# A change to a kernel

A Trainium2 kernel in raw Bass. Each change is traced through the code before it is run; then its result is given, and at the end why.

## The inputs

From the reference program:

~~~python
D_MODEL = 1024
BATCH = 1
SEQ = 256
DEPTH = 1
D_MIX = D_MODEL
D_CONV = D_MIX // 2
D_RET = D_MIX - D_CONV
N_RET_HEADS = 4
RET_HEAD_DIM = D_RET // N_RET_HEADS
CONV_WIDTH = 31
CHUNK = 128
D_FF = ((8 * D_MODEL // 3 + 255) // 256) * 256
D_PLE = 256
ROPE_BASE = 10000.0
EPS = 1e-6
D_IN = 2 * D_CONV + 4 * D_RET
GRID_W = 64
MEM_LEN = 256
HG_HEADS = 8
HG_DIM = 128
HG_WIDTH = HG_HEADS * HG_DIM
HG_CHUNK = 64
NA_HEADS = 8
NA_DIM = 64
NA_WIDTH = NA_HEADS * NA_DIM
NA_KH = 8
NA_KW = 16
CA_HEADS = 4
CA_DIM = 128
CA_WIDTH = CA_HEADS * CA_DIM
N_BRANCH = 3
D_FF_2 = 2816
CONV_W = 3
F_FLOOR = 1e-12
MASK_NEG = -1e30
IN_SIZES = (HG_WIDTH,) * 5 + (NA_WIDTH,) * 3 + (CA_WIDTH,) + (D_MODEL,) * N_BRANCH
IN_COLS = sum(IN_SIZES)
_drawn_inputs = setup_inputs
def setup_inputs(seed=0):
    out = dict(first_inputs(seed))
    for name, value in second_inputs(seed + 1).items():
        if name != "x":
            out[name + "_2"] = value
    return out
def setup_inputs(seed=0):
    import zlib
    import numpy as np
    out = dict(_drawn_inputs(seed))
    spreads = {}
    factors = {'mix_pre_norm': 4.206,
     'conv_dw_b': 4.367,
     'conv_ln_w': 7.924,
     'conv_ln_b': 8.0,
     'mix_post_norm': 7.139,
     'ffn_pre_norm': 7.204,
     'ffn_post_norm': 8.0,
     'ple_post_norm': 27.666,
     'norm_mix_2': 8.0,
     'hg_gnorm_2': 8.0,
     'na_rpb_2': 33.574,
     'mem_norm_2': 21.428,
     'norm_ffn_2': 19.438,
     'conv_b_2': 39.753,
     'norm_final_2': 21.562}
    for name, (base, spread) in spreads.items():
        noise = np.random.default_rng([zlib.crc32(name.encode()), seed]).standard_normal(out[name].shape)
        drawn = base * np.exp(spread * noise) if base else spread * noise
        out[name] = __import__('jax').numpy.asarray(drawn.astype(out[name].dtype))
    for name, factor in factors.items():
        out[name] = (out[name] * factor).astype(out[name].dtype)
    return out
~~~

## The kernel

This version passes the check below. Parts that the changes do not touch are left out, as marked.

~~~python
from contextlib import ExitStack
import numpy as np
import concourse.bass as bass
from concourse import mybir
P = 128
D = 1024
S = 256
KT = D // P
DC = 512
DFF = 2816
FT = DFF // P
CW = 31
# ... lines 13 to 20 left out
RET = 4
# ... lines 22 to 26 left out
PJ = 3
# ... lines 28 to 65 left out
        before = [m for m in RING if m < n and b in filled_banks(m) + read_banks(m)]
# ... lines 67 to 114 left out
CONST = {"ident": 0, "m512": P, "m128": 2 * P, "eye": 3 * P, "mask": 3 * P + 32}
# ... lines 116 to 129 left out
def program(nc, x_tok, mem_tok, pt, wstream, wproj, vecs, gains, consts, rope_tab, decay_tab, rpb, out, toep, uconv):
    ctx = ExitStack()
    with ctx:
        def sb(name, shape):
            return ctx.enter_context(nc.sbuf_tensor(name, [P] + shape, F32))
        def sem(name):
            return ctx.enter_context(nc.semaphore(name))
# ... lines 137 to 145 left out
            return nc.alloc_sbuf_tensor_at(name, [P] + shape, dt, offset=offset)
        w_hi = place("w_hi", [UNITS, UB, P], R32)
        w_lo = place("w_lo", [UNITS, UB, P], R32)
        h_both = place("h", [KT, 2, S], R32)
        h = h_both[:].rearrange("p k b s -> p b k s")
        arena = (top[0] + 127) // 128 * 128
        top[0] = arena + 1024 * ARENA_KIB
        raw = place("raw", [RAW, 16, P])
        x = place("x", [2, D])
        y = place("y", [KT, S])
        sq = place("sq", [KT, S])
        vec = place("vec", [NVEC])
        con = place("con", [NCONST])
        rstd = place("rstd", [2 * S])
        std = place("std", [S])
        sums = place("sums", [3, len(TOKEN_NORMS)])
        eps = place("eps", [1])
        spare = place("spare", [16])
        gate_tmp = place("gate_tmp", [2, 2, S])
        prod_tmp = place("prod_tmp", [2, S])
        mem_k = place("mem_k", [CA, S])
        mem_v = place("mem_v", [2, DC])
        lb = place("lb", [6, 16])
        soft = place("soft", [2, 3, 2])
        def at(kib, name, *shape, dt=F32):
            assert 1024 * kib + 4 * np.prod(shape) <= 1024 * ARENA_KIB, name
            return place(name, list(shape), dt, offset=arena + int(1024 * kib))
        conv_in = at(0, "conv_in", 4, CW + 1 + S)
        conv_y = at(5, "conv_y", 4, S)
        q_raw = at(9, "q_raw", RET, S)
        k_raw = at(13, "k_raw", RET, S)
        v_ret = at(17, "v_ret", 2, DC)
        g_ret = at(21, "g_ret", RET, S)
        o_ret = at(25, "o_ret", RET, S)
        s_ret = at(29, "s_ret", RET, 384)
        ret_inv = at(29, "ret_inv", RET, S)
        decay = at(35, "decay", RET, 384)
        rope_a = at(41, "rope_a", RET, S)
        rope_b = at(45, "rope_b", RET, S)
        rope = at(49, "rope", 2, S)
        mem_n = at(51, "mem_n", 2, KT, S, dt=R32)
        u4 = at(67, "u4", len(PACKED) * 4, UW)
        w_conv = at(76, "w_conv", len(PACKED), 4 * PACKS, 32)
        mem = at(25, "mem", 2, D)
        mix = at(35, "mix", 2, KT, S, dt=R32)
        ff = at(0, "ff", 2, FT, S, dt=R32)
        w_ple = at(9, "w_ple", 2, D)
        p_in = at(17, "p_in", 2, S)
        ple_p = at(75, "ple_p", 2, D)
        gain = {name: at(kib, "gain_" + name, D)
                for name, kib in (("mix_pre", 41), ("mem", 45), ("mix_post", 67), ("ffn_pre", 71), ("ffn_post", 44), ("ple_post", 67), ("mix2", 71),
                                  ("ffn2", 80), ("final", 72))}
        f_fb = at(0, "f_fb", 2 * HG, S)
        f_f, f_b = f_fb[:, 0:HG], f_fb[:, HG:]
        k_fb = at(16, "k_fb", 2, HG, S)
        q_bf = at(32, "q_bf", 2, HG, S)
        k_f, k_b, q_b, q_f = k_fb[:, 0], k_fb[:, 1], q_bf[:, 0], q_bf[:, 1]
        v_hg = at(48, "v_hg", 2, D)
        st_hg = at(56, "st_hg", HG, 4 * P)
        k_mix = [gate_tmp[:].rearrange("p a b s -> p (a b) s"),
                 at(80, "k_mix", 4, S)[:]]
        v_na = at(72, "v_na", 2, DC)
        q_ca = at(76, "q_ca", CA, S)
        toep_t = at(0, "toep_t", NA, 6 * 64)
        st_near = prod_tmp[:].rearrange("p a (n c) -> p (a n) c", c=32)
        o_hg = at(16, "o_hg", HG, S)
        hg_sq = at(24, "hg_sq", HG, S)
        merged = at(24, "merged", KT, S)
        o_hg_s = at(32, "o_hg_s", 2, HG, S, dt=R32)
        merged_s = at(32, "merged_s", 2, KT, S, dt=R32)
        probs = at(48, "probs", 2, 2 * S)
# ... lines 217 to 219 left out
        ksum = sq
        gate_hg = sq
# ... lines 222 to 224 left out
        q_tok = sq[:].rearrange("p a s -> p (a s)").rearrange("p (t d) -> p t d", t=2)
        squares = gate_tmp[:].rearrange("p a b s -> p (a b s)")
        ring = ctx.enter_context(nc.psum_tensor("ring", [P, PJ + 1, 2, S], F32))
        pj = [ring[:, i] for i in range(PJ)]
        st = ring[:, PJ].rearrange("p a s -> p (a s)")
        acc = ctx.enter_context(nc.psum_tensor("acc", [P, 2, D], F32))
        acc4 = acc[:].rearrange("p t (b a s) -> p (t b) a s", b=2, a=2)
        sc = [acc[:, i // 2, 512 * (i % 2):512 * (i % 2) + 512] for i in range(4)]
# ... lines 233 to 245 left out
        mix_hi = sem("mix_hi")
        mix_ready = sem("mix_ready")
        ret_full = sem("ret_full")
        ret_squares = sem("ret_squares")
        ret_stat = sem("ret_stat")
        ret_root = sem("ret_root")
        f_hi = sem("f_hi")
        up_full = sem("up_full")
        summed = sem("summed")
        acc_done = sem("acc_done")
        mean_ready = sem("mean_ready")
        dev_ready = sem("dev_ready")
        e_ready = sem("e_ready")
        t_full = sem("t_full")
        t_turned = sem("t_turned")
        t_hi = sem("t_hi")
        proj_done = sem("proj_done")
        hg_hi = sem("hg_hi")
        hg_split = sem("hg_split")
        att_ready = sem("att_ready")
        merge_full = sem("merge_full")
        merge_hi = sem("merge_hi")
        freed = {"act": sem("freed_act"), "dve": sem("freed_dve")}
        gate_done = sem("gate_done")
        sq_ready = sem("sq_ready")
        stat_done = sem("stat_done")
        root_done = sem("root_done")
        eps_ready = sem("eps_ready")
        stat_read = sem("stat_read")
        x_ready = sem("x_ready")
        pad_ready = sem("pad_ready")
        conv_ready = sem("conv_ready")
        conv_stored = sem("conv_stored")
# ... lines 279 to 284 stand in the diff
        s_ready = sem("s_ready")
        o_copied = sem("o_copied")
        lb_exp = sem("lb_exp")
        lb_ready = sem("lb_ready")
        ff_ready = sem("ff_ready")
        gates_ready = sem("gates_ready")
        level_ready = sem("level_ready")
        st_diag = sem("st_diag")
        st_mask = sem("st_mask")
        st_far = sem("st_far")
        st_cross = sem("st_cross")
        hg_squares = sem("hg_squares")
        hg_stat = sem("hg_stat")
        hg_root = sem("hg_root")
        hg_inv = sem("hg_inv")
        hg_spread = sem("hg_spread")
        hg_out = sem("hg_out")
        toep_zero = sem("toep_zero")
        toep_row = sem("toep_row")
        toep_load = sem("toep_load")
        toep_sel = sem("toep_sel")
        zero_ready = sem("zero_ready")
        logits_ready = sem("logits_ready")
        exp_ready = sem("exp_ready")
        p_ready = sem("p_ready")
        turned = sem("turned")
        pt_ready = sem("pt_ready")
        scored = sem("scored")
        pv_done = sem("pv_done")
        o_att = sem("o_att")
        merge_ready = sem("merge_ready")
        up_lin = sem("up_lin")
        up_conv = sem("up_conv")
        gelu_done = sem("gelu_done")
        dve_chain = sem("dve_chain")
# ... lines 320 to 326 left out
        def mat(name, i=0):
            c = CONST[name] + i * P
            return con[:, c:c + P]
# ... lines 330 to 364 left out
        SC_RET, SC_RO = 0, RET
        SC_LEVEL = 2 * RET
# ... lines 367 to 371 left out
        def level_bank(i):
            return sc[(i + 1) % 4]
# ... lines 374 to 392 left out
        def _(sp):
# ... lines 394 to 400 left out
            for n in range(NSLOTS):
# ... lines 402 to 426 left out
                if n == 8:
                    sp.wait_ge(pad_ready, 2)
                    sp.wait_ge(freed["dve"], freed_count(fi("conv", 3), "dve"))
                    rows = bass.AP(tensor=uconv.tensor, offset=uconv.offset,
                                   ap=[[CW + 1 + S, P], [P * (CW + 1 + S), len(PACKED)], [1, CW + 1 + S]])
                    sp.dma_start(rows, conv_in[:, PACKED[0]:PACKED[0] + len(PACKED)]).then_inc(conv_stored, 16)
                if n == 9:
                    sp.wait_ge(conv_stored, 16)
                    for a in range(TAPS):
                        rows = bass.AP(tensor=uconv.tensor, offset=uconv.offset + a,
                                       ap=[[CW + 1 + S, 32], [32 * (CW + 1 + S), len(PACKED) * 4], [1, UW]])
                        sp.dma_start(u4[32 * a:32 * a + 32], rows).then_inc(conv_loaded, 16)
                if n == FIRST_BLOCK[fi("wout")] // 16 + 2:
                    sp.wait_ge(sc_done, SC_RO + RET)
# ... lines 441 to 464 left out
        def _(pool):
            chain = [0]
            def link(ins):
                chain[0] += 1
                ins.then_inc(pool_chain, 1)
                return chain[0]
# ... lines 471 to 480 left out
            for i in range(len(PACKED)):
# ... lines 482 to 484 left out
                nc.gpsimd.tensor_tensor(w_conv[:, i], eye, taps, ALU.mult).then_inc(w_conv_ready, 1)
# ... lines 486 to 495 left out
            for half in range(2):
# ... lines 497 to 500 left out
                a = link(nc.gpsimd.affine_select(out=lo, in_=lo, compare_op=ALU.is_ge, fill=-1e30, base=55,
# ... lines 502 to 509 left out
        def _(act):
            A = nc.scalar.activation
# ... lines 512 to 521 left out
            def mean_square(name, tt, src, spare_out):
                n = NORM[name, tt]
                A(spare_out, src, ACT.Square, scale=1.0 / 32.0, accum_out=sums[:, 0, n:n + 1]).then_inc(mean_ready, 1)
            def deviation(name, tt):
                n = NORM[name, tt]
                act.wait_ge(mean_ready, n + 1)
                A(sums[:, 1, n:n + 1], sums[:, 0, n:n + 1], ACT.Sqrt, bias=eps[:, 0:1]).then_inc(dev_ready, 1)
# ... lines 529 to 541 left out
            def root(name, n=S):
# ... lines 543 to 545 left out
                A(std[:, 0:n], st[:, 0:n], ACT.Sqrt, bias=eps[:, 0:1]).then_inc(root_done, 1)
            def prime(func):
                prime.count += 1
                A(spare[:, prime.count:prime.count + 1], spare[:, 0:1], func)
# ... lines 550 to 565 left out
            def copy_fill(name, j, dst, func=None, view=None):
# ... lines 567 to 570 left out
                else:
                    A(dst, src, func).then_inc(freed["act"], 1)
            act.wait_ge(eps_ready, 2)
            prime(ACT.Sqrt)
# ... lines 575 to 588 left out
            act.wait_ge(load_params, 32)
            for j in range(4):
                wait_fill("conv", j)
                wait_gate_slot(act, "conv", j)
                A(gate_tmp[:, gate_slot("conv", j), 0], bank("conv", j)[:, 1], ACT.Sigmoid).then_inc(gate_done, 1)
            act.wait_ge(lb_exp, 1)
            A(lb[:, 1], lb[:, 0], ACT.Exp).then_inc(lb_exp, 1)
            for j in range(2):
                copy_fill("qk", j, q_raw[:, 2 * j:2 * j + 2])
            for j in range(2):
                copy_fill("qk", 2 + j, k_raw[:, 2 * j:2 * j + 2])
            for i, t in enumerate(PACKED):
                act.wait_ge(packed_conv, i + 1)
                A(conv_y[:, t], sc[t][:, 0:S], ACT.Identity, bias=col("dw_b", t)).then_inc(packed_out, 1)
            prime(ACT.Sqrt)
            for j in range(2):
                copy_fill("v", j, v_ret[:, :, 256 * j:256 * j + 256])
                turned_hi("mem", 2 * j)
                turned_hi("mem", 2 * j + 1)
            act.wait_ge(conv_ready, 2)
            A(sq[:, 0:4], conv_y[:], ACT.Square).then_inc(sq_ready, 1)
            root("ln_var")
            copy_fill("g", 0, g_ret[:, 0:2], ACT.Silu)
            act.wait_ge(conv_ready, 3)
            for j in range(4):
                A(conv_y[:, j], conv_y[:, j], ACT.Silu, bias=col("ln_b", j), scale=col("ln_w", j)).then_inc(mix_full, 1)
            act.wait_ge(s_ready, RET)
            for g in range(2):
                act.wait_ge(mix_full, 2 * g + 2)
                nc.scalar.copy(mix[:, 0, 2 * g:2 * g + 2], conv_y[:, 2 * g:2 * g + 2]).then_inc(mix_hi, 1)
            copy_fill("g", 1, g_ret[:, 2:4], ACT.Silu)
            prime(ACT.Sqrt)
            for hd in range(RET):
# ... lines 622 to 633 stand in the diff
            def proj_out(k):
                act.wait_ge(proj_done, k + 1)
                nc.scalar.copy(ple_p[:, k // 2, 512 * (k % 2):512 * (k % 2) + 512], flat(bank("proj", k))
                               ).then_inc(freed["act"], 1)
            feed(end_unit("wout"))
            sum_squares("wout", "mix_post", 0)
            feed_next("wout", 1)
            x_squares("wout", "ffn_pre", 0)
            sum_squares("wout", "mix_post", 1)
            proj_out(0)
            turned_hi("wout", 0)
            turned_hi("wout", 1)
            x_squares("wout", "ffn_pre", 1)
            proj_out(1)
            feed_next("wout", 2)
            proj_out(2)
            turned_hi("wout", 2)
            turned_hi("wout", 3)
            feed_next("wout", 3)
            proj_out(3)
            feed_next("wout", 4)
            for j in range(23):
                if j < 22:
                    wait_fill("ff", j)
                    wait_summed(act, "ff", j)
                    wait_gate_slot(act, "ff", j)
                    A(gate_tmp[:, gate_slot("ff", j), 0], bank("ff", j)[:, 0], ACT.Silu).then_inc(gate_done, 1)
                if j:
                    wait_read(act, "ff", j - 1)
                    nc.scalar.copy(ff[:, 0, j - 1], prod_tmp[:, (j - 1) % 2]).then_inc(f_hi, 1)
            prime(ACT.Sqrt)
            feed(end_unit("down"))
            sum_squares("down", "ffn_post", 0)
# ... lines 667 to 676 left out
            def ple_gate(tt):
                wait_sum(act, "ple", tt)
                A(y_tok[:, tt], acc[:, tt], ACT.Sigmoid).then_inc(gate_done, 1)
# ... lines 680 to 690 left out
            prime(ACT.Sqrt)
# ... lines 692 to 706 left out
            for stage, f, k in (("hff", f_f, k_f), ("hfb", f_b, k_b)):
                for j in range(4):
                    wait_fill(stage, j)
                    A(f[:, 2 * j:2 * j + 2], bank(stage, j)[:], ACT.Sigmoid)
                    A(k[:, 2 * j:2 * j + 2], bank(stage, j)[:], ACT.Sigmoid, scale=-1.0).then_inc(freed["act"], 1)
            def diagonal():
                act.wait_ge(sc_done, SC_LEVEL + 1)
                nc.scalar.copy(st_near.rearrange("p a c -> p (a c)"), sc[0][:]).then_inc(st_diag, 1)
# ... lines 715 to 718 left out
            def spread_far(i):
                b = LEVELS[i]
                act.wait_ge(sc_done, SC_LEVEL + 1 + i + 1)
                banks = [sc[2]] if b == 32 else [sc[3], sc[0]]
# ... lines 723 to 729 left out
            def cross():
                prime(ACT.Sqrt)
                for g in range(4):
                    act.wait_ge(sc_done, SC_CROSS + g + 1)
                    nc.scalar.copy(st_hg[:, 2 * g:2 * g + 2, P:3 * P],
                                   sc[g][:].rearrange("p (a b) -> p a b", a=2)).then_inc(st_cross, 1)
            def hg_outputs():
                for g in range(4):
                    act.wait_ge(sc_done, SC_HGO + g + 1)
                    o = sc[g][:].rearrange("p (a b) -> p a b", a=2)
                    A(hg_sq[:, 2 * g:2 * g + 2], o, ACT.Square).then_inc(hg_squares, 1)
                    nc.scalar.copy(o_hg[:, 2 * g:2 * g + 2], o).then_inc(o_copied, 1)
                    if g >= 2:
                        half = slice((g - 2) * S, (g - 1) * S)
                        act.wait_ge(hg_stat, g - 1)
                        A(rstd[:, half], st[:, half], ACT.Sqrt, bias=eps[:, 0:1]).then_inc(hg_root, 1)
# ... lines 746 to 768 left out
            def att_exp(a):
                act.wait_ge(logits_ready, a + 1)
                for t in range(2):
                    if HEADS[a][0] == "na":
                        src, scale = probs[:, a % 2, t * S:t * S + S], 1.0
                    else:
                        src, scale = sc[a % 2][:, t * S:t * S + S], float(P) ** -0.5
                    ins = A(probs[:, a % 2, t * S:t * S + S], src, ACT.Exp, bias=soft[:, a % 2, 0, t:t + 1],
                            scale=scale, accum_out=soft[:, a % 2, 1, t:t + 1])
                ins.then_inc(exp_ready, 1)
            def att_turn(a):
# ... lines 780 to 782 left out
                nc.scalar.copy(probs_t[:, a % 2], sc[2][:]).then_inc(pt_ready, 1)
            def att_out(a):
# ... lines 785 to 788 left out
                if kind == "ca":
                    nc.scalar.copy(o_ca[:, 0, i], sc[3][:, 0:S]).then_inc(o_att, 1)
                else:
                    nc.scalar.copy(o_na[:, 0, i // 2], sc[3][:, 0:S]).then_inc(o_att, 1)
# ... lines 793 to 802 left out
            for i, (name, j) in enumerate(MERGE_FILLS):
                wait_fill(name, j)
                wait_gate_slot(act, name, j)
                A(gate_tmp[:, gate_slot(name, j), 0], bank(name, j)[:, 0], ACT.Tanh, scale=0.5).then_inc(gate_done, 1)
# ... lines 807 to 810 left out
            prime(ACT.Sqrt)
# ... lines 812 to 820 left out
            for j in range(24):
                if j < 22:
# ... lines 823 to 826 left out
                    for i in range(2):
                        ins = A(gate_tmp[:, j % 2, i], bank("up", j)[:, i], ACT.Identity,
                                bias=col("conv_b", 22 * i + j), scale=col("conv_w", 44 + 22 * i + j))
                    ins.then_inc(up_lin, 1)
                if 1 <= j <= 22:
                    i = j - 1
                    wait_read(act, "up", i)
                    A(gate_tmp[:, i % 2, 0], gate_tmp[:, i % 2, 0], ACT.Gelu_apprx_tanh).then_inc(gelu_done, 1)
# ... lines 835 to 837 left out
            prime(ACT.Sqrt)
# ... lines 839 to 842 left out
        def _(dve):
            V = nc.vector
            chain = [0]
            def link(ins):
                chain[0] += 1
                ins.then_inc(dve_chain, 1)
                return chain[0]
            def after(n):
                dve.wait_ge(dve_chain, n)
            def over(v, n):
                return v.unsqueeze(1).to_broadcast([P, n, S])
            def root(name, dst, n=S):
                dve.wait_ge(root_done, ROOTS.index(name) + 1)
                V.reciprocal(dst, std[:, 0:n]).then_inc(stat_read, 1)
# ... lines 857 to 875 left out
            def inverse(name, tt):
                n = NORM[name, tt]
                dve.wait_ge(dev_ready, n + 1)
                after(link(V.reciprocal(sums[:, 2, n:n + 1], sums[:, 1, n:n + 1])))
                return sums[:, 2, n:n + 1]
            def sum_scaled(name, tt):
                dve.wait_ge(mean_ready, NORM[name, tt] + 1)
                return link(V.tensor_tensor(y_tok[:, tt], acc[:, tt], gain[name][:], ALU.mult))
            def post_add(name, tt, scaled):
                r = inverse(name, tt)
                after(scaled)
                V.scalar_tensor_tensor(out=x[:, tt], in0=y_tok[:, tt], scalar=r, in1=x[:, tt], op0=ALU.mult,
# ... lines 888 to 891 left out
            def normed(src, name, tt, signal):
                r = inverse(name, tt)
                for half in range(2):
                    c = slice(512 * half, 512 * half + 512)
                    V.scalar_tensor_tensor(out=y_tok[:, tt, c], in0=src[:, tt, c], scalar=r, in1=gain[name][:, c],
                                           op0=ALU.mult, op1=ALU.mult).then_inc(signal, 1)
# ... lines 898 to 905 left out
            V.memset(eps[:], EPS).then_inc(eps_ready, 1)
# ... lines 907 to 917 left out
            def tap(j):
# ... lines 919 to 922 left out
                if w == 0:
                    seen[j] = link(V.tensor_scalar(conv_y[:, j], src, weight, col("dw_b", j), ALU.mult, ALU.add))
                    return
                after(seen[j])
                ins = V.scalar_tensor_tensor(out=conv_y[:, j], in0=src, scalar=weight, in1=conv_y[:, j],
                                             op0=ALU.mult, op1=ALU.add)
                if min(tap_of) == CW:
                    ins.then_inc(conv_ready, 1)
                else:
                    seen[j] = link(ins)
# ... lines 933 to 939 left out
            for j in range(4):
# ... lines 941 to 943 left out
                V.tensor_tensor(conv_in[:, j, CW - 1:CW - 1 + S], bank("conv", j)[:, 0], gate_tmp[:, gate_slot("conv", j), 0],
                                ALU.mult).then_inc(freed["dve"], 1)
# ... lines 946 to 953 left out
            def rope_of(i, t):
                wait_read(dve, "qk", 2 * i + 1)
                if i:
                    dve.wait_ge(rope_ready, 1)
                V.tensor_tensor(rope_a[:], t[:], over(rope[:, 0], 4), ALU.mult)
                for a, b in ((0, 64), (64, 0)):
                    sin = rope[b:b + 64, 1].unsqueeze(1).to_broadcast([64, 4, S])
                    n = link(V.tensor_tensor(rope_b[a:a + 64], t[b:b + 64], sin, ALU.mult))
                after(n)
                V.tensor_tensor(t[:], rope_a[:], rope_b[:], ALU.add).then_inc(rope_ready, 1)
            for j in range(4):
                feed_behind("qk", j)
                taps(7)
            dve.wait_ge(load_side, 48)
            rope_of(0, q_raw)
            rope_of(1, k_raw)
            dve.wait_ge(lb_exp, 2)
            after(link(V.reciprocal(lb[:, 2], lb[:, 1])))
            after(link(V.tensor_tensor(lb[:, 3], lb[:, 1], lb[:, 2], ALU.mult)))
            after(link(V.tensor_tensor(lb[:, 4], lb[:, 3], lb[:, 3], ALU.subtract)))
            after(link(V.tensor_scalar(lb[:, 4], lb[:, 4], 0.0, 1.0, ALU.max, ALU.min)))
            V.tensor_scalar(lb[:, 5], lb[:, 4], -1.0, 1.0, ALU.mult, ALU.add).then_inc(lb_ready, 1)
            for j in range(2):
                feed_behind("v", j)
                turned_lo("mem", 2 * j)
                turned_lo("mem", 2 * j + 1)
                taps(8)
            dve.wait_ge(stat_done, STAT["ln_mean"] + 1)
            V.tensor_copy(rstd[:, S:2 * S], st[:, 0:S]).then_inc(stat_read, 1)
            dve.wait_ge(stat_read, STAT["ln_mean"] + 1)
            V.tensor_tensor(conv_y[:], conv_y[:], over(rstd[:, S:2 * S], 4), ALU.subtract).then_inc(conv_ready, 1)
            root("ln_var", rstd[:, 0:S])
            V.tensor_tensor(conv_y[:], conv_y[:], over(rstd[:, 0:S], 4), ALU.mult).then_inc(conv_ready, 1)
            feed_behind("g", 0)
# ... lines 988 to 1001 stand in the diff
                lo_part(mix, full, 2 * p, 2 * p + 2).then_inc(mix_ready, 1)
            mix_lo(0)
# ... lines 1004 to 1017 stand in the diff
            wait_gain("mix_post")
            wait_gain("ffn_pre")
            scaled = sum_scaled("mix_post", 0)
            post_add("mix_post", 0, scaled)
            feed_next("wout", 1)
            x_normed("wout", "ffn_pre", 0, t_full)
            scaled = sum_scaled("mix_post", 1)
            post_add("mix_post", 1, scaled)
            turned_lo("wout", 0)
            turned_lo("wout", 1)
            x_normed("wout", "ffn_pre", 1, t_full)
            turned_lo("wout", 2)
            feed_next("wout", 2)
            turned_lo("wout", 3)
            feed_next("wout", 4)
            def ff_lo(j):
                ff_lo.count += 1
                dve.wait_ge(f_hi, ff_lo.count)
                V.tensor_tensor(ff[:, 1, j], prod_tmp[:, j % 2], as_f32(ff[:, 0, j]), ALU.subtract).then_inc(ff_ready, 1)
            ff_lo.count = 0
            def add_halves(name, j):
                dve.wait_ge(pe_step, fill_step(fi(name, j)))
                b = wide(name, j)
                V.tensor_reduce(bank(name, j), b.rearrange("p i a s -> p i s a"), AX.X, ALU.add).then_inc(summed, 1)
            dve.wait_ge(toep_zero, 16)
            for j in range(23):
                if j < 22:
                    gates[0] += 1
                    add_halves("ff", j)
                    feed_behind("ff", j)
                    wait_gate(gates[0])
                    if j >= 2:
                        dve.wait_ge(ff_ready, j - 1)
                    V.tensor_tensor(prod_tmp[:, j % 2], bank("ff", j)[:, 1], gate_tmp[:, gate_slot("ff", j), 0],
                                    ALU.mult).then_inc(freed["dve"], 1)
# ... lines 1053 to 1070 left out
            def ple_product(tt):
# ... lines 1072 to 1074 left out
                V.tensor_tensor(q_tok[:, tt], y_tok[:, tt], ple_p[:, tt], ALU.mult).then_inc(e_ready, 1)
                dve.wait_ge(e_ready, tt + 1)
                return link(V.tensor_tensor(y_tok[:, tt], q_tok[:, tt], gain["ple_post"][:], ALU.mult))
# ... lines 1078 to 1092 left out
            for j in range(4):
# ... lines 1094 to 1096 left out
                q_scaled.append(link(V.tensor_scalar(q_s[:, 2 * j:2 * j + 2], q_s[:, 2 * j:2 * j + 2],
                                                     float(P) ** -0.5, None, ALU.mult)))
            k_scaled = []
            for d, (stage, f, k, q) in enumerate((("hff", f_f, k_f, q_f), ("hfb", f_b, k_b, q_b))):
                for j in range(4):
                    feed_fill(stage, j)
                    wait_read(dve, stage, j)
                    two = slice(2 * j, 2 * j + 2)
                    for t in (2 * j, 2 * j + 1):
                        c = d * 8 + t
                        last = link(V.tensor_scalar(f[:, t], f[:, t], lb[:, 5, c:c + 1],
                                                    lb[:, 4, c:c + 1], ALU.mult, ALU.add))
                    for t in (2 * j, 2 * j + 1):
                        c = d * 8 + t
                        scaled = link(V.tensor_scalar(k[:, t], k[:, t], lb[:, 5, c:c + 1], None, ALU.mult))
                    k_scaled.append(scaled)
                    after(last)
                    last = link(V.tensor_scalar(f[:, two], f[:, two], 1e-12, None, ALU.max))
                    if d:
                        after(k_scaled[4 + j])
                        V.tensor_tensor(ksum[:, two], k_f[:, two], k_b[:, two], ALU.add)
                    feed_behind(stage, j)
                    after(max(last, q_scaled[j]))
                    ins = V.tensor_tensor(q[:, two], q_s[:, two], f[:, two], ALU.mult)
# ... lines 1121 to 1132 left out
            def grow(i):
# ... lines 1134 to 1142 left out
                V.tensor_tensor(qf, qf, bc(fa), ALU.mult)
                V.tensor_tensor(kf, kf, bc(fb_), ALU.mult)
                V.tensor_tensor(qb, qb, bc(bb_), ALU.mult)
                after(link(V.tensor_tensor(kb, kb, bc(ba), ALU.mult)))
                ga, gb = halves(f_fb[:])
                V.tensor_tensor(ga[:, :, 0:1], ga[:, :, 0:1], gb[:, :, 0:1], ALU.mult).then_inc(level_ready, 1)
                dve.wait_ge(level_ready, i + 2)
            for e, (name, j) in enumerate(SIDE_FILLS):
# ... lines 1151 to 1154 left out
                if e == CROSS_AFTER:
                    gated = []
                    for g in range(4):
                        dve.wait_ge(o_copied, RET + g + 1)
                        o = o_hg[:, 2 * g:2 * g + 2]
                        gated.append(link(V.scalar_tensor_tensor(out=o, in0=o, scalar=col("gnorm"),
                                                                 in1=gate_hg[:, 2 * g:2 * g + 2],
                                                                 op0=ALU.mult, op1=ALU.mult)))
                        if g >= 2:
                            half = rstd[:, (g - 2) * S:(g - 1) * S]
                            dve.wait_ge(hg_root, g - 1)
                            V.reciprocal(half, half).then_inc(hg_inv, 1)
                if e == CROSS_AFTER + 1:
                    for g in range(5):
                        if g < 4:
                            dve.wait_ge(hg_spread, 1)
                            after(gated[g])
                            o = o_hg[:, 2 * g:2 * g + 2]
                            V.scalar_tensor_tensor(out=o, in0=spread_root(g), scalar=4.0, in1=o, op0=ALU.mult,
                                                   op1=ALU.mult).then_inc(hg_out, 1)
# ... lines 1175 to 1177 left out
            def att_logits(a):
# ... lines 1179 to 1184 left out
                if HEADS[a][0] == "na":
                    for t in range(2):
                        d0 = (3 - 2 * t - 1) * 64
                        rows = lambda v: v.rearrange("p (r c) -> p r c", c=64)
                        n = link(V.scalar_tensor_tensor(out=rows(probs[:, par, t * S:t * S + S]),
                                                        in0=rows(sc[par][:, t * S:t * S + S]), scalar=64.0 ** -0.5,
                                                        in1=rows(toep_t[:, HEADS[a][1], d0:d0 + S])[:, :, ::-1],
                                                        op0=ALU.mult, op1=ALU.add))
                    after(n)
                    src, scale = probs[:, par], -1.0
                else:
                    src, scale = sc[par][:], -float(P) ** -0.5
                n = link(V.tensor_reduce(soft[:, par, 0], src.rearrange("p (t j) -> p t j", t=2), AX.X, ALU.max))
                after(n)
                V.tensor_scalar(soft[:, par, 0], soft[:, par, 0], scale, None, ALU.mult).then_inc(logits_ready, 1)
            def att_norm(a):
                par = a % 2
                dve.wait_ge(exp_ready, a + 1)
                after(link(V.reciprocal(soft[:, par, 2], soft[:, par, 1])))
                for t in range(2):
                    ins = V.tensor_scalar(probs[:, par, t * S:t * S + S], probs[:, par, t * S:t * S + S],
                                          soft[:, par, 2, t:t + 1], None, ALU.mult)
                ins.then_inc(p_ready, 1)
            def att_lo(a):
# ... lines 1209 to 1214 left out
                V.tensor_tensor(o[:, 1, t], sc[3][:, 0:S], as_f32(o[:, 0, t]), ALU.subtract).then_inc(att_ready, 1)
# ... lines 1216 to 1220 left out
            for i, (name, j) in enumerate(MERGE_FILLS):
# ... lines 1222 to 1228 left out
                if name == "mhg":
                    V.scalar_tensor_tensor(out=merged[:, j], in0=gv, scalar=1.0, in1=yv, op0=ALU.add,
                                           op1=ALU.mult).then_inc(freed["dve"], 1)
                else:
                    if i - 2 >= 16:
                        dve.wait_ge(merge_full, i - 2 - 16 + 1)
                    elif i - 2 >= 8:
                        after(added[i - 2])
                    V.scalar_tensor_tensor(out=prod_tmp[:, i % 2], in0=gv, scalar=1.0, in1=yv, op0=ALU.add,
                                           op1=ALU.mult).then_inc(freed["dve"], 1)
                    wait_read(dve, name, j)
                    if name == "mna":
                        after(added[i - 8])
                    ins = V.tensor_tensor(merged[:, j], merged[:, j], prod_tmp[:, i % 2], ALU.add)
                    if name == "mna":
                        ins.then_inc(merge_full, 1)
                    else:
                        added[i] = link(ins)
# ... lines 1247 to 1255 left out
            def half_added(tt):
                wait_sum(dve, "wout2", tt)
                V.scalar_tensor_tensor(out=x[:, tt], in0=acc[:, tt], scalar=0.5, in1=x[:, tt], op0=ALU.mult,
# ... lines 1259 to 1269 left out
            for j in range(24):
                if j < 22:
# ... lines 1272 to 1275 left out
                    for i in range(2):
                        t = gate_tmp[:, j % 2, i]
                        ct = 22 * i + j
                        n = link(V.scalar_tensor_tensor(out=t[:, 1:S], in0=b[:, i, 0:S - 1], scalar=col("conv_w", ct),
                                                        in1=t[:, 1:S], op0=ALU.mult, op1=ALU.add))
                    for i in range(2):
                        t = gate_tmp[:, j % 2, i]
                        ct = 22 * i + j
                        if i == 0:
                            after(n)
                        ins = V.scalar_tensor_tensor(out=t[:, 0:S - 1], in0=b[:, i, 1:S], scalar=col("conv_w", 88 + ct),
                                                     in1=t[:, 0:S - 1], op0=ALU.mult, op1=ALU.add)
# ... lines 1288 to 1290 left out
                if 1 <= j <= 22:
# ... lines 1292 to 1295 left out
                    V.tensor_tensor(prod_tmp[:, i % 2], gate_tmp[:, i % 2, 0], gate_tmp[:, i % 2, 1], ALU.mult
# ... lines 1297 to 1304 left out
        def _(pe):
            mm = nc.tensor.matmul
# ... lines 1307 to 1329 left out
            def tile_out(dst, src, kts=KT, ready=None, turn=0):
                for n in range(kts):
# ... lines 1332 to 1335 left out
                    for i, (a, b) in enumerate(PASSES):
                        last = mm(dst, w[a], src[:, b, kt], start=n == 0 and i == 0, stop=n == kts - 1 and i == 2)
                    step(last, at_block[0])
            def wide_pair(name, j, ready):
                b = open_fill(name, j)
                for i in range(2):
                    both = b[:, i].rearrange("p a s -> p (a s)")
                    for kt in range(KT):
# ... lines 1344 to 1346 left out
                        mm(both, w[0], h_both[:, kt].rearrange("p a s -> p (a s)"), start=kt == 0, stop=False)
                        last = mm(b[:, i, 0], w[1], h[:, 0, kt], start=False, stop=kt == KT - 1)
# ... lines 1349 to 1353 left out
            def token_pair(name, j, src, between=None):
# ... lines 1355 to 1357 left out
                for tt in range(2):
                    for kt in range(KT):
                        if between is not None and (tt, kt) in between:
                            between[tt, kt]()
                        for i, (wa, xa) in enumerate(PASSES):
                            last = mm(b[:, tt], src[:, xa, kt, tt * P:tt * P + P], ws[kt][wa],
# ... lines 1364 to 1373 left out
            def turn(name, k, src):
# ... lines 1375 to 1380 left out
                for c in range(4):
                    t = (4 * q + c) * P
                    last = nc.tensor.transpose(b[:, c * P:c * P + P], src[:, tt, t:t + P], mat("ident"))
                last.then_inc(t_turned, 1)
            def stream(name, src, kts, ready, head=0, tail=4, ahead_of=None):
# ... lines 1386 to 1390 left out
                for place_in_order, (i, tts) in enumerate(order):
# ... lines 1392 to 1397 left out
                    for tt in tts:
                        ready(i, tt)
                        for p, (a, b) in enumerate(((0, 0), (0, 1), (1, 0))):
                            w = (w_hi, w_lo)[a]
                            for g in range(2):
                                last = mm(acc[:, tt, 512 * g:512 * g + 512], src(b, i, tt),
# ... lines 1404 to 1413 left out
            def warm(n, where):
                for _ in range(4 * n):
                    mm(where, mat("ident"), mat("ident"), start=True, stop=True)
            pe.wait_ge(load_ident, 16)
            warm(5, sc[0][:, 0:P])
            for k in range(4):
                turn("first", k, y_tok)
            warm(1, sc[0][:, 0:P])
# ... lines 1422 to 1426 left out
            def conv_packed(i, t):
                for m in range(PACKS):
                    for g in range(4):
                        last = mm(sc[t][32 * g:32 * g + 32, 0:S], w_conv[:, i, g * PACKS + m],
                                  u4[:, 4 * i + g, TAPS * m:TAPS * m + S], start=m == 0, stop=m == PACKS - 1)
                last.then_inc(packed_conv, 1)
            pe.wait_ge(w_conv_ready, len(PACKED))
            pe.wait_ge(conv_loaded, 16 * TAPS)
            for i, t in enumerate(PACKED):
                conv_packed(i, t)
            for j in range(2):
                token_pair("v", j, h)
                turn("mem", 2 * j, y_tok)
                turn("mem", 2 * j + 1, y_tok)
            pe.wait_ge(packed_out, len(PACKED))
            pe.wait_ge(conv_ready, 1)
            for t in range(4):
                last = mm(st[:, 0:S], mat("m512"), conv_y[:, t], start=t == 0, stop=t == 3)
            last.then_inc(stat_done, 1)
            fill = open_fill("g", 0)
            tile_out(fill[:, 0], h)
            wait_stat("ln_var")
            pe.wait_ge(sq_ready, SQ_BEFORE["ln_var"] + 1)
            for t in range(4):
                last = mm(st[:, 0:S], mat("m512"), sq[:, t], start=t == 0, stop=t == 3)
            last.then_inc(stat_done, 1)
            tile_out(fill[:, 1], h)
            pe.wait_ge(rope_ready, 2)
            for hd in range(RET):
                mm(sc[hd][:, 0:S], k_raw[:, hd, 0:P], q_raw[:, hd, :], start=True, stop=True)
                mm(sc[hd][:, S:S + P], k_raw[:, hd, P:S], q_raw[:, hd, P:S], start=True, stop=True
                   ).then_inc(sc_done, 1)
            pair("g", 1, h)
            for hd in range(RET):
                pe.wait_ge(s_ready, hd + 1)
                mm(sc[hd][:, 0:S], v_ret[:, 0, hd * P:hd * P + P], s_ret[:, hd, 0:S], start=True, stop=False)
                mm(sc[hd][:, P:S], v_ret[:, 1, hd * P:hd * P + P], s_ret[:, hd, S:S + P], start=False, stop=True
                   ).then_inc(sc_done, 1)
# ... lines 1465 to 1479 stand in the diff
            def proj(k):
                b = flat(open_fill("proj", k))
                tt, half = divmod(k, 2)
                pe.wait_ge(load_ple, 32)
                for kt in range(2):
                    last = mm(b, p_in[:, kt, tt * P:tt * P + P], w_ple[:, kt, 512 * half:512 * half + 512],
                              start=kt == 0, stop=kt == 1)
                last.then_inc(proj_done, 1)
            proj(0)
            turn("wout", 0, y_tok)
            turn("wout", 1, y_tok)
            proj(1)
            proj(2)
            turn("wout", 2, y_tok)
            turn("wout", 3, y_tok)
            proj(3)
            for j in range(22):
                wide_pair("ff", j, h_turned("wout"))
            def ff_kt(first, wide_name):
                def ready(i, tt):
                    if i == 0 and tt == 1:
                        wait_summed(pe, wide_name, 20)
                    if tt == 0:
                        pe.wait_ge(ff_ready, first + i + 1)
                return ready
            def ff_part(b, i, tt):
                return ff[:, b, i, tt * P:tt * P + P]
            def h_part(b, i, tt):
                return h[:, b, i, tt * P:tt * P + P]
            def ple_ready(i, tt):
                if i % 4 == 0:
                    wait_turned("down", 2 * tt + i // 4)
# ... lines 1512 to 1525 left out
            def diagonal():
                pe.wait_ge(level_ready, 1)
                for hd in range(HG):
                    for tt in range(2):
                        c = 32 * (2 * hd + tt)
                        for lo in range(0, P, 32):
                            t = slice(tt * P + lo, tt * P + lo + 32)
                            last = mm(sc[0][lo:lo + 32, c:c + 32], ksum[:, hd, t], q_s[:, hd, t], start=True, stop=True)
                last.then_inc(sc_done, 1)
            def level(i):
# ... lines 1536 to 1542 left out
                for hd in range(HG):
# ... lines 1544 to 1546 left out
                    for tt in range(2):
                        c = w * ((2 * hd + tt) % (512 // w))
                        for lo in range(0, P, w):
# ... lines 1550 to 1557 left out
                            last = mm(out_[lo:lo + w, c:c + w], keys, queries, start=True, stop=True)
                last.then_inc(sc_done, 1)
            def cross():
# ... lines 1561 to 1563 left out
                for g in range(4):
                    for a in range(2):
                        hd = 2 * g + a
                        mm(sc[g][:, a * S:a * S + P], tile(k_f, hd, 0), tile(q_f, hd, 1), start=True, stop=True)
                        last = mm(sc[g][:, a * S + P:a * S + S], tile(k_b, hd, 1), tile(q_b, hd, 0),
                                  start=True, stop=True)
                    last.then_inc(sc_done, 1)
            def hg_value(g):
                pe.wait_ge(st_cross, g + 1)
                for a in range(2):
                    hd = 2 * g + a
                    o = sc[g][:, a * S:a * S + S]
                    mm(o, v_hg[:, 0, hd * P:hd * P + P], st_hg[:, hd, 0:S], start=True, stop=False)
                    last = mm(o, v_hg[:, 1, hd * P:hd * P + P], st_hg[:, hd, S:2 * S], start=False, stop=True)
                last.then_inc(sc_done, 1)
            def hg_mean(half):
# ... lines 1580 to 1582 left out
                for n in range(4):
                    last = mm(st[32 * n:32 * n + 32, half * S:half * S + S], mat("m128")[:, 0:32],
# ... lines 1585 to 1592 left out
            def hg_spread_roots():
                pe.wait_ge(o_copied, RET + 4)
                for half in range(2):
                    pe.wait_ge(hg_inv, half + 1)
                    for n in range(4):
                        rows = slice(32 * n, 32 * n + 32)
                        last = mm(sc[n][:, half * S:half * S + S],
                                  mat("m128")[rows], rstd[rows, half * S:half * S + S], start=True, stop=True)
# ... lines 1601 to 1616 left out
            def att_scores(a):
                kind, i = HEADS[a]
                if kind == "na":
# ... lines 1620 to 1622 left out
                    for t in range(2):
                        for lo in (0, 64):
                            last = mm(sc[lo // 64][:, t * S:t * S + S], q_na[lo:lo + 64, i // 2, t * P:t * P + P],
# ... lines 1626 to 1634 left out
                for t in range(2):
                    last = mm(sc[a % 2][:, t * S:t * S + S], q_ca[:, i, t * P:t * P + P], mem_k[:, i, :],
                              start=True, stop=True)
                last.then_inc(scored, 1)
            def att_transpose(a):
# ... lines 1640 to 1642 left out
                for jt in range(2):
                    for t in range(2):
                        last = nc.tensor.transpose(sc[2][:, jt * S + t * P:jt * S + t * P + P],
                                                   probs[:, a % 2, t * S + jt * P:t * S + jt * P + P],
                                                   mat("ident"))
                last.then_inc(turned, 1)
            def att_values(a):
                kind, i = HEADS[a]
                if kind == "na":
# ... lines 1652 to 1655 left out
                    for jt in range(2):
                        for lo in (0, 64):
                            c = (i - 1) * 64 + lo
                            last = mm(sc[3][lo:lo + 64, 0:S], v_na[:, jt, c:c + 64],
# ... lines 1660 to 1667 left out
                for jt in range(2):
                    last = mm(sc[3][:, 0:S], v[:, jt], probs_t[:, a % 2, jt * S:jt * S + S],
# ... lines 1670 to 1694 left out
            for k in range(4):
                turn("wout2", k, y_tok)
                if k == 1:
                    warm(3, st[:, 0:P])
# ... lines 1699 to 1701 left out
def host_layout(inputs):
# ... lines 1703 to 1770 left out
    decay = np.zeros((P, RET, 384), np.float64)
    rel = (np.arange(S)[None, :] - idx[:, None]).astype(np.float64)
    for hd in range(RET):
# ... lines 1774 to 1792 left out
def kernel(**inputs):
# ... lines 1794 to 1800 left out
    uconv = nc.dram_tensor("uconv", (len(PACKED) * P, CW + 1 + S), F32, kind="Internal").ap()
# ... lines 1802 to 1805 left out
~~~

## The check

Each version is built for the chip and then run in the instruction-level simulator with its race detector on. The run must end, and the outputs must be finite and agree with the reference within bounds. A version can fail by a data race, a semaphore race, a deadlock, NaN or inf, wrong values, a read of memory that it has not written, or a refusal by the build. The simulator fills memory that was never written with NaN and refuses most reads of bytes that still belong to an earlier tile. The race detector takes semaphore waits and drains, with what follows from them, as order. Queue order serves between TensorE's matmuls and transposes, except in the row-tile case below; on another engine it does not order a compute instruction's write after an earlier compute instruction's read, whatever the distance. It also counts as data races, when nothing orders them, two engines on one PSUM bank and 32-partition quadrant, reads included; two matmuls from different row tiles of one tiling mode into one bank and quadrant; and two Pool instructions in which different Q7 cores both read or both write the same 16 partitions, the cores being counted from each operand's start partition. A wait on an engine's compute instruction covers its earlier compute instructions. Most reads of SBUF or PSUM bytes last written under another tensor's name are refused, padding included.

## Change 1, to the kernel above

~~~diff
--- before.py
+++ after.py
@@ -279,6 +279,8 @@
         conv_loaded = sem("conv_loaded")
         w_conv_ready = sem("w_conv_ready")
         packed_conv = sem("packed_conv")
+        ret_inverse = sem("ret_inverse")
+        ret_spread = sem("ret_spread")
         packed_out = sem("packed_out")
         rope_ready = sem("rope_ready")
         sc_done = sem("sc_done")
@@ -622,12 +624,11 @@
                 act.wait_ge(sc_done, SC_RO + hd + 1)
                 A(sq[:, 4 + hd], sc[hd][:, 0:S], ACT.Square).then_inc(ret_squares, 1)
                 nc.scalar.copy(o_ret[:, hd], sc[hd][:, 0:S]).then_inc(o_copied, 1)
-            for hd in range(RET):
-                act.wait_ge(ret_stat, hd + 1)
-                A(ret_inv[:, hd], sc[hd][:, 0:S], ACT.Sqrt, bias=eps[:, 0:1]).then_inc(ret_root, 1)
+            act.wait_ge(ret_stat, 1)
+            A(rstd[:, 0:S], st[:, 0:S], ACT.Sqrt, bias=eps[:, 0:1]).then_inc(ret_root, 1)
             copy_fill("memk", 0, mem_k[:, 0:2])
             for g in range(2):
-                act.wait_ge(ret_full, g + 1)
+                act.wait_ge(ret_full, 2 * g + 2)
                 nc.scalar.copy(mix[:, 0, 4 + 2 * g:6 + 2 * g], o_ret[:, 2 * g:2 * g + 2]).then_inc(mix_hi, 1)
             copy_fill("memk", 1, mem_k[:, 2:4])
             prime(ACT.Sqrt)
@@ -988,14 +989,14 @@
             for hd in range(RET):
                 dve.wait_ge(sc_done, SC_RET + hd + 1)
                 V.tensor_tensor(s_ret[:, hd], sc[hd][:, 0:384], decay[:, hd], ALU.mult).then_inc(s_ready, 1)
-            def ret_norm(hd):
-                dve.wait_ge(ret_root, hd + 1)
-                after(link(V.reciprocal(ret_inv[:, hd], ret_inv[:, hd])))
-                ret_norm.done = link(V.tensor_tensor(o_ret[:, hd], o_ret[:, hd], ret_inv[:, hd], ALU.mult))
             def ret_gate(g):
-                after(ret_norm.done)
+                dve.wait_ge(o_copied, 2 * g + 2)
                 o = o_ret[:, 2 * g:2 * g + 2]
-                V.tensor_tensor(o, o, g_ret[:, 2 * g:2 * g + 2], ALU.mult).then_inc(ret_full, 1)
+                return link(V.tensor_tensor(o, o, g_ret[:, 2 * g:2 * g + 2], ALU.mult))
+            def ret_norm(hd, gated):
+                after(gated)
+                V.scalar_tensor_tensor(out=o_ret[:, hd], in0=sc[hd][:, 0:S], scalar=4.0, in1=o_ret[:, hd],
+                                       op0=ALU.mult, op1=ALU.mult).then_inc(ret_full, 1)
             def mix_lo(p):
                 dve.wait_ge(mix_hi, p + 1)
                 full = conv_y[:, 2 * p:2 * p + 2] if p < 2 else o_ret[:, 2 * p - 4:2 * p - 2]
@@ -1004,14 +1005,14 @@
             mix_lo(1)
             feed_behind("g", 1)
             wait_read(dve, "g", 1)
-            ret_norm(0)
-            ret_norm(1)
-            ret_gate(0)
+            gated = [ret_gate(g) for g in range(2)]
+            dve.wait_ge(ret_root, 1)
+            V.reciprocal(rstd[:, 0:S], rstd[:, 0:S]).then_inc(ret_inverse, 1)
             feed_behind("memk", 0)
-            ret_norm(2)
+            dve.wait_ge(ret_spread, 1)
+            for hd in range(RET):
+                ret_norm(hd, gated[hd // 2])
             mix_lo(2)
-            ret_norm(3)
-            ret_gate(1)
             mix_lo(3)
             feed_behind("memk", 1)
             feed(end_unit("wout"))
@@ -1465,15 +1466,19 @@
             wait_turned("mem", 3)
             fill = open_fill("memk", 0)
             tile_out(fill[:, 0], mem_n)
+            pe.wait_ge(ret_squares, RET)
             for hd in range(RET):
-                pe.wait_ge(ret_squares, hd + 1)
-                pe.wait_ge(o_copied, hd + 1)
-                mm(sc[hd][:, 0:S], mat("m128"), sq[:, 4 + hd], start=True, stop=True).then_inc(ret_stat, 1)
+                last = mm(st[32 * hd:32 * hd + 32, 0:S], mat("m128")[:, 0:32], sq[:, 4 + hd], start=True, stop=True)
+            last.then_inc(ret_stat, 1)
             tile_out(fill[:, 1], mem_n)
+            pe.wait_ge(o_copied, RET)
+            pe.wait_ge(ret_inverse, 1)
+            for hd in range(RET):
+                rows = slice(32 * hd, 32 * hd + 32)
+                last = mm(sc[hd][:, 0:S], mat("m128")[rows], rstd[rows, 0:S], start=True, stop=True)
+            last.then_inc(ret_spread, 1)
             pair("memk", 1, mem_n)
             def wout_ready(i, tt):
-                if tt == 0 and i == 0:
-                    pe.wait_ge(ret_root, RET)
                 if tt == 0 and i % 2 == 0:
                     pe.wait_ge(mix_ready, i // 2 + 1)
             stream("wout", lambda b, i, tt: mix[:, b, i, tt * P:tt * P + P], KT, wout_ready)
~~~

### Trace

1. Hunks in order.
 - Semaphores `ret_inverse` and `ret_spread` are added.
 - ACT: four Sqrt reads of `sc[hd]` into `ret_inv` become one Sqrt of `st[:, 0:S]` into `rstd[:, 0:S]`. The `ret_full` waits become 2 and 4.
 - DVE, definitions: `ret_gate` now runs first, gated by `o_copied`. `ret_norm` reads `sc[hd]` from PSUM with factor 4.0 and increments `ret_full`.
 - DVE, schedule: two gates, one reciprocal of `rstd`, a feed, a wait on `ret_spread`, four norms, then `mix_lo(2)` and `mix_lo(3)`.
 - PE: four 32-column matmuls into `st`, then four 32-row matmuls into `sc[0..3]`. `wout_ready` loses `pe.wait_ge(ret_root, RET)`.

2. Values. `mat("m128")[:, 0:32]` against `sq[:, 4 + hd]` puts the statistic of head hd on partitions 32hd to 32hd+31 of `st`. After the root and reciprocal, `mat("m128")[rows]` with 32 rows sums 32 equal entries. If m128 holds 1/128, as its name and its earlier use as a mean say, the result is 32/128 = 1/4 of the inverse root, and `scalar=4.0` restores it. Gate and norm are both products, so swapping them changes only rounding. Closed.

3. Is `st` free when PE writes it? Its last readers were DVE's `ln_mean` copy and ACT's `root("ln_var")`. PE passed `wait_stat("ln_var")` before the variance matmuls. `pe.wait_ge(ret_squares, RET)` waits on ACT instructions issued after `root("ln_var")`, and so covers it. `st` is `ring[:, PJ]`, 2 x 256 fp32 = 2 KiB, one bank. The four outputs lie in four different quadrants, so each `start=True` clears only its own, as the Trainium skill's PSUM page states. All four use the same 128 rows, so there is no row-tile conflict. Closed.

4. Is `rstd[:, 0:S]` free when ACT writes it? DVE last read it in the product that raises `conv_ready` to 3, and ACT has passed `act.wait_ge(conv_ready, 3)`. ACT's Sqrt reads `st` after `ret_stat` 1, which sits on the last of the four matmuls; matmuls complete in program order. DVE's reciprocal waits `ret_root` 1, and PE's reads wait `ret_inverse` 1. Every row 0 to 127 is written before use. Closed.

5. Is `sc[hd]` free for the spread? The retention outputs there are read by ACT's Square and copy, and `pe.wait_ge(o_copied, RET)` covers all eight reads. The operands start at partitions 0, 32, 64 and 96 on both sides. The four row tiles write four distinct banks, since `sc[i]` is 512 fp32 of `acc`. Closed for the spread itself.

6. DVE operands. `ret_gate(g)` waits `o_copied` 2 or 4, and `wait_read(dve, "g", 1)` precedes it, so `g_ret` is written. Each gate returns a chain count and `ret_norm` calls `after(gated)`, so the in-place rewrite of `o_ret` is ordered. `scalar_tensor_tensor` has one PSUM tensor and one SBUF tensor, which is legal. `ret_full` goes 1, 2, 3, 4, and ACT's waits of 2 and 4 match head pairs 0-1 and 2-3. Closed.

7. Is there a cycle? ACT goes squares, `ret_root`, `copy_fill("memk", 0)`, then `ret_full` 2. DVE gives `ret_inverse` before `feed_behind("memk", 0)`, and only then waits for `ret_spread`. PE needs `ret_inverse` only after the second memk tile. Along the printed waits, stat, root, inverse, spread, norm and `mix_hi` form a line, not a ring. The bodies of the feeds are left out, but no printed wait points backward. Closed as far as printed.

8. Who protects `sc` after the spread? DVE now reads `sc[0..3]` in `ret_norm`. The next printed PE writer of these banks is `stream("wout", ...)`, whose matmul goes to `acc[:, tt, 512 * g:512 * g + 512]`: tt = 0 is `sc[0]` and `sc[1]`, tt = 1 is `sc[2]` and `sc[3]`. Its printed gate is now `pe.wait_ge(mix_ready, i // 2 + 1)` alone. For i = 0 that is `mix_ready` 1, raised by `mix_lo(0)`. In DVE order `mix_lo(0)` and `mix_lo(1)` run before the gates, the reciprocal and the norms. So counts 1 and 2 are reached before `ret_norm(0)` is issued. Only i = 4 asks for count 3, raised by `mix_lo(2)` after all four norms; by then i = 0 to 3 may have written the accumulators.

9. Does something else on PE order it? Between the spread and the stream stands `pair("memk", 1, mem_n)`. It writes a ring bank, and a ring of PJ = 3 asks for an older fill to be released: with fills g0, g1, memk0, memk1 in turn, that is g0, read by ACT before the norms. It gives no wait on `ret_full` or on DVE after `ret_spread`. PE's own `ret_spread` increment says nothing of DVE's read.

10. Could the weights order it? `stream` must wait for its split weights, and those waits and the feed bodies are left out. If DVE delivered the first wout unit only in `feed_behind("memk", 1)` or `feed(end_unit("wout"))`, both after the norms, a wait on it would cover them. If it came in `feed_behind("memk", 0)`, it precedes `ret_spread` and covers nothing. In the ff loop `feed_behind("ff", j)` follows `add_halves`, which waits for fill j to finish; that suggests a feed into slots fill j released, further ahead than fill j+1. On that reading the feed behind memk0 already reaches wout. The printed lines do not settle it.

11. Was the removed wait a real guard? Formerly ACT's Sqrt was the last reader of `sc[hd]`, and `pe.wait_ge(ret_root, RET)` covered exactly that read at i = 0, tt = 0. The last reader is now DVE, and no wait on `ret_full` replaces it.

12. Remaining places. Dropping `ret_inv` leaves `s_ret` and its arena bytes without a second name, and no printed line reads `ret_inv` any more. `ret_root` now reaches 1, and its only printed wait asks for 1. Later writers of `st` follow PE's wait on `ret_inverse`, which follows ACT's read. Closed.

13. Weighing. Arithmetic, counts and operand rules hold. The one open access is the wout matmul overwriting `sc[0]` and `sc[1]`, and then `sc[2]` and `sc[3]`, while DVE's `ret_norm` reads them: the printed waits leave it unordered, and only an unseen weight wait could close it. Two engines in one bank and quadrant without order count as a data race, even if memk1 usually takes longer than the norms. The forecast is a data race on the `acc` banks, with a pass possible if the first wout weights are fed after the norms.

Verdict before the run: it fails with a data race (chance of passing: 36 in 100).

### Result

The version failed with a data race.

~~~text
PsumBankConflict: PSUM bank conflict (core 0): PE WRITE(acc) and the earlier DVE READ(acc) both use PSUM bank 4, partitions 0-31, and nothing orders them: the earlier instruction is DVE instruction #146 and engine PE is only synchronized with DVE instructions through #144.
Prior Instruction I-2665 : DVE TensorScalarPtr wait:S[dve_chain]>=74 out=[dt.float32@o_ret_75_set:[[1024, 128], [1, 256]]] in=[dt.float32@acc_set:[[2048, 128], [1, 256]], 4, dt.float32@o_ret_75_set:[[1024, 128], [1, 256]]] op0=AluOpType.mult reverse0=False op1=AluOpType.mult reverse1=False apply_transpose=False is_tensor_scalar_addr=False is_scalar_tensor_tensor=True is_tensor_tensor_scan=False negate_second_output=False  update:S[ret_full]++1
Current Instruction I-4926 :  PE Matmult wait:S[mix_ready]>=1 out=[dt.float32@acc_set:[[2048, 128], [1, 512]]] in=[dt.float32r@w_hi_49_set:[[4096, 128], [1, 512]], dt.float32r@mix_86_set:[[4096, 128], [1, 128]]] start_tensor_calc=True stop_tensor_calc=False tile_size=(128, 128) tile_position=(0, 0) 
~~~

## Trying a fix

Steps 8 and 11 found this fault. PSUM bank 4 is `sc[0]`: DVE #146 is `ret_norm(0)` reading it, and PE's wout matmul waits only for `mix_ready` 1, covering DVE through #144. A wait for all four `ret_full` increments at the stream's start protects all four `sc` banks.

~~~diff
--- before.py
+++ after.py
@@ -1480,4 +1480,6 @@
             pair("memk", 1, mem_n)
             def wout_ready(i, tt):
+                if tt == 0 and i == 0:
+                    pe.wait_ge(ret_full, RET)
                 if tt == 0 and i % 2 == 0:
                     pe.wait_ge(mix_ready, i // 2 + 1)
~~~

`ret_full` reaches 4 when the last `ret_norm` completes, so every DVE read of `sc` precedes the first wout matmul. The norms wait for the gates and for `ret_spread`, which PE issues earlier, so no printed wait closes a cycle. The count is exactly `RET`, and ACT already waits on it. The remaining risk is a second fault that this race hid, such as a left-out wait on the old count of `ret_root`; a pass is likely. Chance of passing: 87 in 100.

The patched version passed the check.

The run confirms that the added wait orders the norms before the wout matmuls; the patched version was not run on a chip. The patch cures the fault and keeps every hunk of the change except the bare gate of `wout_ready`. It gives up any overlap of `ret_norm(2)` and `ret_norm(3)` with the tt = 0 matmuls, which write only `sc[0]` and `sc[1]`. One sentence before this run needs correcting: `mix_ready` 1 does not cover DVE through #144. `mix_lo(0)`, which raises it, comes before `mix_lo(1)`, two gates and the reciprocal, so it is #141 at the latest if `ret_norm(0)` is #146. PE's wait on `ret_inverse` already covers DVE through the reciprocal, which is later, and still does not reach the norm.

## Why change 1 failed

The deciding rule comes from the check and the Trainium skill's PSUM page: two engines on one bank and quadrant must be ordered. That page says the chip does not arbitrate, raises `PSUM_COLLISION` and returns wrong read data. Before the change, the wait on `ret_root` covered the last reader. A chip is exposed whenever the accesses overlap; even without overlap, an early matmul would overwrite the spread. How often that occurs was not measured.

The trace in hindsight. Step 8 decided it, and step 11 named the lost guard correctly.

Step 12 holds a false sentence: the change does not drop `ret_inv`. No hunk of it touches `ret_inv = at(29, "ret_inv", RET, S)`, and the patched version still has that line. Those arena bytes have other names besides, `mem` at 25 KiB and `ff` at 0 among them. Nothing hung on it, since no printed line uses `ret_inv` after the change.

Step 10 rested on left-out feed bodies and guessed where the first wout unit is delivered. The message settles that doubt: no weight wait covered the norm's read. Step 9's ring release likewise gave no cover.

The patched version keeps the statistic, spread, factor 4.0 and wait counts of steps 2 to 7, so those closures stand under the check.

To carry over. When a change moves the last read of a shared PSUM bank to another engine, find the bank's next writer and check that its wait covers the new reader. A semaphore which that engine raises earlier in its own program does not.
